# A change to a kernel

A Trainium2 kernel in raw Bass. Each change is traced through the code before it is run; then its result is given, and at the end why.

## The inputs

From the reference program:

~~~python
D_MODEL = 1024
BATCH = 1
SEQ = 512
DEPTH = 1
DEC_BATCH = 8
DEC_SEQ = 1
PAST_LEN = 4096
PAGE_SIZE = 128
CHUNK = 128
A_HEADS = 8
A_HEAD_DIM = D_MODEL // A_HEADS
A_WIDTH = A_HEADS * A_HEAD_DIM
B_HEAD_DIM = 64
B_HEADS = D_MODEL // B_HEAD_DIM
B_WIDTH = B_HEADS * B_HEAD_DIM
W_LORA = 64
A_LORA = 64
G_LORA = 128
SHIFT_WIDTH = 3 * B_WIDTH + W_LORA + A_LORA + G_LORA
OFF_U = 0
OFF_V = A_WIDTH
OFF_SHIFT = 2 * A_WIDTH
OFF_GATE_A = OFF_SHIFT + SHIFT_WIDTH
OFF_GATE_B = OFF_GATE_A + D_MODEL
IN_COLS = OFF_GATE_B + D_MODEL
N_GROUPS = 4
EXPERTS_PER_GROUP = 8
N_EXPERTS = N_GROUPS * EXPERTS_PER_GROUP
TOP_K = 2
D_EXPERT = 256
RMS_EPS = 1e-6
LN_EPS = 1e-5
GN_EPS = 64e-5
kernel_name = 'hybrid_sgu_rwkv7_hmoe_step'
~~~

The reference program's inputs, by name, type and shape:

~~~text
x_prompt: float32 [1, 512, 1024]
x_sample: float32 [8, 1, 1024]
state_wkv: float32 [1, 8, 16, 64, 64]
state_shift: float32 [1, 8, 3328]
norm_mix_w: float32 [1, 1024]
w_in: float32 [1, 1024, 7424]
sgu_ln_w: float32 [1, 8, 128]
sgu_ln_b: float32 [1, 8, 128]
sgu_w_s: float32 [1, 8, 128, 128]
sgu_b: float32 [1, 8, 128]
rwkv_mu: float32 [1, 3328]
w_lora_up: float32 [1, 64, 1024]
w_bias: float32 [1, 1024]
a_lora_up: float32 [1, 64, 1024]
a_bias: float32 [1, 1024]
g_lora_up: float32 [1, 128, 1024]
k_k: float32 [1, 1024]
k_a: float32 [1, 1024]
r_k: float32 [1, 16, 64]
lnx_w: float32 [1, 16, 64]
lnx_b: float32 [1, 16, 64]
proj_a: float32 [1, 1024, 1024]
proj_b: float32 [1, 1024, 1024]
w_out: float32 [1, 1024, 1024]
norm_ffn_w: float32 [1, 1024]
router_group: float32 [1, 1024, 4]
router_group_bias: float32 [1, 4]
router_expert: float32 [1, 1024, 32]
router_expert_bias: float32 [1, 32]
moe_w_gate: float32 [1, 32, 1024, 256]
moe_w_up: float32 [1, 32, 1024, 256]
moe_w_down: float32 [1, 32, 256, 1024]
norm_final_w: float32 [1024]
~~~

## The kernel

This version passes the check below. Parts that the changes do not touch are left out, as marked.

~~~python
import math
from collections import namedtuple
from contextlib import ExitStack
import concourse.bass as bass
from concourse import mybir
F32 = mybir.dt.float32
I32 = mybir.dt.int32
ALU = mybir.AluOpType
ACT = mybir.ActivationFunctionType
AX = mybir.AxisListType
P = 128
D = 1024
NK = D // P
TP = 512
TS = 8
T = TP + TS
TH = T // 2
NT = TP // P
HD = 64
NP = D // P
CH = 64
# ... lines 22 to 26 left out
OFF_SHIFT = 2 * D
SHIFT = 3 * D + 256
NSH = SHIFT // P
OFF_GA = OFF_SHIFT + SHIFT
OFF_GB = OFF_GA + D
NE = 32
# ... lines 33 to 35 left out
CAP = P // 2
# ... lines 37 to 49 left out
RKV = (1, 0, 2)
# ... lines 51 to 54 left out
    def __init__(self, eng, sem, base=0):
        self.eng, self.sem, self.n, self.base = eng, sem, 0, base
# ... lines 57 to 70 left out
        step.did(eng.scalar_tensor_tensor(out=t, in0=t, scalar=-0.5, in1=x, op0=ALU.mult, op1=ALU.mult))
        step.wait()
        step.did(eng.scalar_tensor_tensor(out=y, in0=t, scalar=1.5, in1=y, op0=ALU.add, op1=ALU.mult))
# ... lines 74 to 79 left out
    start, rows = VEC[name]
# ... lines 81 to 83 left out
    def sem(name):
        sems.append(nc.alloc_semaphore(name))
        return sems[-1]
# ... lines 87 to 95 left out
        step.did(eng.affine_select(out=view, in_=view, compare_op=op, fill=fill, base=base,
                                   pattern=pattern, channel_multiplier=cm))
# ... lines 98 to 111 left out
        rows = m.causal[HD * half:HD * (half + 1), :]
# ... lines 113 to 132 left out
    step.did(eng.scalar_tensor_tensor(out=out, in0=diff[:, :], scalar=mu, in1=cols[:, 1:T + 1],
                                      op0=ALU.mult, op1=ALU.add))
    step.wait()
def first_rows(eng, m, pair, own, sem):
    other = slice(HD, P) if own.start == 0 else slice(0, HD)
    which = own.start // HD
    first = m.cum[own, pair, 0:CH]
# ... lines 140 to 175 left out
    def do(ins):
        step.did(ins)
        step.wait()
# ... lines 179 to 187 left out
def product(eng, bank, w, x, first=True, last=True):
    for k in range(NK // 2):
        ins = eng.matmul(bank[:, 0:TH], w[:, k, :], x[:, k, :], start=(first and k == 0), stop=(last and k == NK // 2 - 1),
                         skip_group_check=True)
# ... lines 192 to 208 left out
def phase_inputs(nc, m, a):
    ctx, sb, ps, sem = open_phase(nc)
    with ctx:
# ... lines 212 to 214 left out
        before = [sb(f"rk_before{e}", [P, T]) for e in range(2)]
# ... lines 216 to 222 left out
        ms = sb("x_ms", [P, NT + 1])
# ... lines 224 to 227 left out
        rows = m.k_flat[:, 0:P]
# ... lines 229 to 309 left out
        def _(eng):
# ... lines 311 to 319 left out
            def load(s):
                first = OFF_SHIFT + RKV[s % 3] * D + s // 3 * 2 * P
# ... lines 322 to 340 left out
        def _(eng):
            def turn_x(at, j):
# ... lines 343 to 347 left out
                for h in range(2):
                    if at >= 2:
                        eng.wait_ge(s_xe, 2 * (at - 2) + h + 1)
                    for k in range(4):
                        kk = 4 * h + k
# ... lines 353 to 447 left out
        def _(eng):
# ... lines 449 to 465 left out
            def turned(s):
                eng.wait_ge(s_prod, 7 * s + 1)
                if s >= 2:
                    eng.wait_ge(s_mixed, 2 * (s - 2) + 2)
                eng.activation(cols[s % 2][0][:, late], bank_x[:, 0:TH], ACT.Copy).then_inc(s_t1, 1)
            for n in range(2):
                eng.wait_ge(s_lp, n + 1)
                eng.activation(split(xcols[:, n, 1:T + 1]), halves(psl[n]), ACT.Copy).then_inc(s_le, 1)
# ... lines 474 to 476 left out
                if n == 0:
                    eng.activation(m.lora_in[0:HD, :], xs[0:HD, 0, :], ACT.Tanh).then_inc(s_lora, 1)
                    eng.activation(m.lora_in[HD:P, :], xs[HD:P, 0, :], ACT.Copy).then_inc(s_lora, 1)
# ... lines 480 to 492 left out
            def kept_sums(p):
                eng.wait_ge(s_bo, p + 1)
                eng.activation(split(ta[p % 2][:, :]), halves(psz), ACT.Copy).then_inc(s_bo_read, 1)
# ... lines 496 to 521 left out
            def shifted(s, e):
                c = at_row(s % 3, s // 3 * 2 + e)
                mu, src = vec(m, "rwkv_mu")[:, c:c + 1], cols[s % 2][e]
# ... lines 525 to 531 left out
                eng.activation(before[e][:, 1:TP], src[:, 1:TP], ACT.Copy, scale=mu).then_inc(s_before, 1)
            def first_block(s):
                eng.wait_ge(s_prod, 7 * s + 3)
                eng.activation(cols[s % 2][0][:, early], bank_x[:, 0:TH], ACT.Copy).then_inc(s_xf, 1)
# ... lines 536 to 571 left out
        def _(eng):
            def root(first, last):
                at = slice(first, last)
                eng.wait_ge(s_sq, last)
                eng.tensor_scalar(ms[:, at], ms[:, at], 1.0 / D, RMS_EPS, ALU.mult, ALU.add).then_inc(s_ms, 1)
                eng.wait_ge(s_ms, 2 if first else 1)
                rsqrt(eng, Steps(eng, s_rstd, RSQRT_STEPS if first else 0), rstd[:, at], ms[:, at], half[:, at])
            def columns(at, j):
                n = P if j < NT else TS
                for h in range(2):
                    eng.wait_ge(s_xt, 2 * at + h + 1)
                    w = vec(m, "norm_mix_w")[:, 4 * h:4 * h + 4].unsqueeze(2).to_broadcast([P, 4, n])
                    src = psx[2 * (at % 2) + h][:, 0:4 * n].rearrange("p (k t) -> p k t", t=n)
                    eng.tensor_tensor(m.xT[:, 4 * h:4 * h + 4, j * P:j * P + n], src, w, ALU.mult).then_inc(s_xe, 1)
            eng.memset(ms[:, :], 1.0).then_inc(s_zero, 1)
# ... lines 587 to 764 left out
def load_uv(eng, m, a, slot, h):
    for n, off in enumerate((OFF_V, 0)):
        eng.dma_start(m.w_uv[:, slot, n], w_cols(a["w_in"], slice(h * P + off, h * P + off + P))).then_inc(m.s_uv[slot], 16)
def phase_chunks(nc, m, a):
    ctx, sb, ps, sem = open_phase(nc)
    with ctx:
# ... lines 771 to 792 left out
        s_mb, s_lk, s_nb, s_bkt, s_v_e, s_x1, s_z1, s_w_e, s_x_e, s_z_e, s_rh_e, s_u_e, s_y_e, s_st, s_s0 = \
            (pair_sems(n) for n in ("mb", "lk", "nb", "bkt", "v_e", "x1", "z1", "w_e", "x_e", "z_e", "rh_e", "u_e",
# ... lines 795 to 801 left out
        def b64(ap, at=0):
# ... lines 803 to 824 left out
        def _(eng):
# ... lines 826 to 840 left out
            def turn_x(c, g):
                eng.wait_ge(s_x1[g], c + 1)
                eng.wait_ge(s_mb[g], c + 1)
# ... lines 844 to 923 left out
            def new_y(c, g):
                mb = mbs[c % 2]
# ... lines 926 to 972 left out
        def _(eng):
# ... lines 974 to 981 left out
            for n, t in ((0, m.r), (2, m.k), (3, m.v), (4, m.kk), (5, m.br)):
                eng.activation(V[:, n, :].rearrange("p (b n) -> p b n", b=TS), t[:, :, TP:T].rearrange("p n b -> p b n"),
                               ACT.Copy).then_inc(s_lw, 1)
# ... lines 985 to 990 left out
            for c in range(NC):
                for g in range(G):
                    eng.wait_ge(s_zt[g], c + 1)
                    eng.activation(Z[:, grp(g), :], b64(bank[g][0]), ACT.Copy).then_inc(s_z1[g], 1)
                for g in range(G):
                    if c:
                        eng.wait_ge(s_st[g], c)
                        eng.wait_ge(s_y[g], c)
                        eng.activation(wv[lo, grp(g), 0, :], st[lo, grp(g), :], ACT.Copy).then_inc(s_s0[g], 1)
                for g in range(G):
                    eng.wait_ge(s_tk[g], c + 1)
                    eng.activation(bkt[:, grp(g), :], b4(bank[g][2]), ACT.Copy).then_inc(s_bkt[g], 1)
                eng.wait_ge(s_tb[1], c + 1)
                eng.activation(wv[hi, grp(1), 0, :], b64(bank[1][3])[hi], ACT.Copy).then_inc(s_v_e[1], 1)
                eng.activation(wv[lo, grp(1), 1, :], b64(bank[1][3])[lo], ACT.Copy).then_inc(s_v_e[1], 1)
                for lv in range(NL):
                    if lv < NL - 1:
                        for g in range(G):
                            eng.wait_ge(s_z[g], c * (NL - 1) + lv + 1)
                            eng.activation(Z[:, grp(g), :], b64(bank[g][2]), ACT.Copy).then_inc(s_z_e[g], 1)
                    if lv == 2:
                        for g in range(G):
                            eng.wait_ge(s_rhs[g], c + 1)
                            eng.activation(rh[:, grp(g), :], b64(bank[g][0]), ACT.Copy).then_inc(s_rh_e[g], 1)
                    for g in range(G):
                        eng.wait_ge(s_x[g], c * NL + lv + 1)
                        eng.activation(X[:, grp(g), :], b64(bank[g][3]), ACT.Copy).then_inc(s_x_e[g], 1)
                    if lv == 0 and c + 1 < NC:
                        exponentials(c + 1)
                    if lv == 3:
                        for g in range(G):
                            eng.wait_ge(s_ry[g], c + 1)
                            eng.activation(m.r[:, grp(g), tokens(c)], b64(bank[g][0], GP * HD), ACT.Copy).then_inc(s_rh_e[g], 1)
                for g in range(G):
                    eng.wait_ge(s_u[g], c + 1)
                    eng.activation(wv[lo, grp(g), 0, :], b64(bank[g][2])[lo], ACT.Copy).then_inc(s_u_e[g], 1)
            for g in range(G):
                eng.wait_ge(s_fin, g + 1)
                eng.activation(sto[:, grp(g), :], b4(bank[g][2])[0:HD], ACT.Copy).then_inc(s_sto, 1)
        @block.vector
        def _(eng):
            step = Steps(eng, s_step)
            def masked_n(c, g):
                eng.wait_ge(s_eo[g], c + 1)
                eng.tensor_tensor(mbs[c % 2][:, grp(g), :], b4(bank[g][0]),
                                  m.causal[:, :].unsqueeze(1).to_broadcast([P, GP, P]), ALU.mult).then_inc(s_mb[g], 1)
# ... lines 1037 to 1043 left out
            def new_state(c, g):
# ... lines 1045 to 1049 left out
                eng.tensor_tensor(st[:, grp(g), :], st[:, grp(g), :],
                                  running(c, CH, CH + 1)[:, grp(g), :].to_broadcast([P, GP, HD]), ALU.mult).then_inc(s_st[g], 1)
# ... lines 1052 to 1096 left out
        def _(eng):
            def with_diagonal(c, g):
                eng.wait_ge(s_mb[g], c + 1)
                eng.tensor_tensor(nb[:, grp(g), :], mbs[c % 2][:, grp(g), 0:CH],
                                  m.ident2[:, :].unsqueeze(1).to_broadcast([P, GP, CH]), ALU.add).then_inc(s_nb[g], 1)
# ... lines 1102 to 1104 left out
                eng.tensor_tensor(X[:, grp(g), :], nb[:, grp(g), :],
                                  m.levels[:, 0, :].unsqueeze(1).to_broadcast([P, GP, CH]), ALU.mult).then_inc(s_x1[g], 1)
# ... lines 1107 to 1155 left out
def phase_gating(nc, m, a):
    ctx, sb, ps, sem = open_phase(nc)
    with ctx:
# ... lines 1159 to 1197 left out
        def _(eng):
            for t, src in ((lnw, a["sgu_ln_w"]), (lnb, a["sgu_ln_b"])):
                eng.dma_start(t[:, :], row(src)).then_inc(s_row, 16)
# ... lines 1201 to 1219 left out
        def _(eng):
            def turn_v(h):
# ... lines 1222 to 1227 left out
                eng.transpose(psx[0:TS, 0:P], gv[:, h % 2, TP:T], m.ident[:, :]).then_inc(s_t, 1)
# ... lines 1229 to 1235 left out
            for h in range(NP + 1):
# ... lines 1237 to 1251 left out
                product(eng, bank_x, w.b21, x.a12, first=False).then_inc(m.s_hp, 1)
# ... lines 1253 to 1255 left out
                product(eng, bank_y, w.t3, x.s3, first=False, last=False).then_inc(m.s_hp, 1)
# ... lines 1257 to 1261 left out
                product(eng, bank_y, w.t4, x.a22, first=False).then_inc(m.s_hp, 1)
                eng.wait_ge(s_sum, sums + 3)
                product(eng, bank_w, w.b22, x.s4, first=False).then_inc(m.s_hp, 1)
# ... lines 1265 to 1290 left out
        def _(eng):
# ... lines 1292 to 1297 left out
            for h in range(NP + 1):
                func = ACT.Gelu_apprx_tanh if h < NP else ACT.Sigmoid
                eng.wait_ge(m.s_hp, 7 * h + 1)
                if 2 <= h < NP:
                    eng.wait_ge(s_t, h - 1)
                eng.activation(tile_a(h)[:, late], bank_x[:, 0:TH], ACT.Copy).then_inc(s_t1, 1)
# ... lines 1304 to 1312 left out
        def _(eng):
            step = Steps(eng, s_step)
            def do(ins):
                step.did(ins)
                step.wait()
# ... lines 1318 to 1337 left out
            def turned(c):
                return pst[:, c * P:(c + 1) * P] if c < NT else psx[0:TS, 0:P]
            def rows(c):
                return P if c < NT else TS
            def moments(h):
                eng.wait_ge(s_t, h + 1)
# ... lines 1344 to 1427 left out
def load_set(eng, m, a, i):
    kind, pair = GATES_AHEAD[i]
    stage_b, proj = pair >= NP // 2, kind == "branch"
    src = (a["proj_b"] if stage_b else a["proj_a"]) if proj else a["w_in"]
    first = (0 if proj else OFF_GB if stage_b else OFF_GA) + pair % (NP // 2) * 2 * P
    eng.dma_start(m.w_set[:, i % SETS], w_cols(src, slice(first, first + 2 * P))).then_inc(m.s_set[i % SETS], 16)
def phase_merge(nc, m, a):
    ctx, sb, ps, sem = open_phase(nc)
    with ctx:
# ... lines 1437 to 1449 left out
        turned, means, squares = psq[:, 0:HD], psq[:, HD:2 * HD], psq[:, 2 * HD:3 * HD]
        by_pair = lambda ap: ap.rearrange("p (n b) -> p n b", b=TS)
        (s_t1, s_sum, s_xg, s_xp, s_g, s_mul, s_mg, s_ws, s_m, s_yc, s_sq, s_v, s_var, s_l, s_og, s_ogs, s_ln, s_rs,
         s_yb, s_step, s_rows) = \
            (sem("m_" + n) for n in ("t1", "sum", "xg", "xp", "g", "mul", "mg", "ws", "m", "yc", "sq", "v", "var", "l",
                                     "og", "ogs", "ln", "rs", "yb", "step", "rows"))
        (s_yst, s_ysr, s_ms, s_ycs, s_sqs, s_vs, s_vars, s_lns, s_rss, s_ybs, s_cv, s_state) = \
            (sem("m_" + n) for n in ("yst", "ysr", "ms", "ycs", "sqs", "vs", "vars", "lns", "rss", "ybs", "cv", "state"))
# ... lines 1458 to 1501 left out
        def _(eng):
# ... lines 1503 to 1531 left out
            for i in range(1, n_sets):
# ... lines 1533 to 1557 left out
                product(eng, bank_x, w.b21, x.a12, first=False).then_inc(m.s_prod, 1)
# ... lines 1559 to 1563 left out
                product(eng, bank_y, w.t3, x.s3, first=False, last=False).then_inc(m.s_prod, 1)
# ... lines 1565 to 1574 left out
                product(eng, bank_y, w.t4, x.a22, first=False).then_inc(m.s_prod, 1)
# ... lines 1576 to 1580 left out
                product(eng, bank_w, w.b22, x.s4, first=False).then_inc(m.s_prod, 1)
# ... lines 1582 to 1589 left out
        def _(eng):
# ... lines 1591 to 1601 left out
            for i in range(1, n_sets):
# ... lines 1603 to 1610 left out
                eng.activation(dst[:, 0, late], bank_x[:, 0:TH], ACT.Copy).then_inc(s_t1, 1)
# ... lines 1612 to 1618 left out
                if p < NP:
# ... lines 1620 to 1622 left out
                    eng.activation(split(og[:, p % 3, :]), halves(psl), ACT.Copy).then_inc(s_og, 1)
                    eng.wait_ge(s_og, p + 1)
                    eng.activation(ogs[:, p, :], og[:, p % 3, TP:T], ACT.Copy).then_inc(s_ogs, 1)
# ... lines 1626 to 1640 left out
            def do(ins):
                step.did(ins)
                step.wait()
# ... lines 1644 to 1814 left out
    for n, src in enumerate((a["moe_w_gate"], a["moe_w_up"])):
# ... lines 1816 to 1822 left out
def phase_tail(nc, m, a):
    ctx, sb, ps, sem = open_phase(nc)
    NTT = NT + 1
    NL = NG + NE
    with ctx:
# ... lines 1828 to 1832 left out
        xn = sb("tl_xn", [P, NTT, D])
        ms = sb("tl_ms", [P, NTT])
# ... lines 1835 to 1847 left out
        member = sb("ro_member", [P, NTT, NE])
        rk = sb("ro_rk", [P, 2, NTT])
        gx = sb("ro_gx", [P, NTT, NG])
        need = sb("ro_need", [P, NE], I32)
# ... lines 1852 to 1861 left out
        xidx = sb("ex_xidx", [P, EXTRA + 1], I32)
        sidx = sb("ex_sidx", [P, NE + EXTRA], I32)
        gidx_now = sb("ex_gidx_now", [P, 1], I32)
# ... lines 1865 to 1870 stand in the diff
        psT = ps("tl_psT", [P, 2, 512])
        psC = ps("tl_psC", [P, 2, 512])
        psr, psl = psC[:, 0, :], psC[:, 1, :]
        pso = (psA, psB)
        psg = (psA[:, 0, :], psA[:, 1, :])
        psd = (psB[:, 0, :], psB[:, 1, :])
        psh = psr
        ranks_of = psl[:, 0:(NTT + 1) * NE].rearrange("p (t e) -> p t e", e=NE)
        totals = psl[:, NTT * NE:(NTT + 1) * NE]
        lists, lists_rs = psl[:, 256:256 + NE], psl[:, 256 + NE:256 + 2 * NE]
        lists_x, lists_x_rs = psl[:, 320:320 + EXTRA], psl[:, 320 + EXTRA:320 + 2 * EXTRA]
        turned_s = psr[:, 320:320 + NK * TS].rearrange("p (k t) -> p k t", t=TS)
        xnT = xnT_all[:, :].rearrange("p (b k t) -> p b k t", b=2, k=NK)
        w_parts = (m.w_out_lo, w_hi[:, :].rearrange("p (k c) -> p k c", c=D))
        xg = xn[:, 0:2, :]
        xgT = xn[:, 2:4, :].rearrange("p a (k s) -> p a k s", s=P)
        yo = xn[:, 4, :].rearrange("p (x c) -> p x c", x=2)
        slots, trial, marks = (t[:, NK * T - 2 * NE:NK * T] for t in m.wide)
        trial, marks = (t.rearrange("p (t e) -> p t e", e=NE) for t in (trial, marks))
# ... lines 1890 to 1896 stand in the diff
        at_list_x = to_x.rearrange("p (c t q) -> p c t q", c=2, q=2 * EXTRA)
        as_slot = lambda flat: flat.rearrange("p (n k f) -> p n k f", n=2, f=DE)
# ... lines 1899 to 1906 left out
        square_out = {0: xn[:, 1, :], NT: xn[:, 1, :], 1: xn[:, 2, :], 2: xn[:, 3, :], 3: xnT_all[:, 0:D]}
        s_x = [sem(f"o_in{j}") for j in range(NTT)]
        s_tok = [sem(f"o_tok{j}") for j in range(NTT)]
        s_keep = [sem(f"o_keep{j}") for j in range(NTT)]
# ... lines 1911 to 1919 stand in the diff
            (sem("e_" + n) for n in ("list", "list_x", "t", "xgT", "gu", "sg", "h", "ht", "hte", "d", "yo", "now", "gate",
                                     "gu_free", "d_free"))
# ... lines 1922 to 1924 left out
        size = [P] * NT + [TS]
        order = (0, NT, 1, 2, 3)
        at = {j: i for i, j in enumerate(order)}
        nth_of = {j: i + 1 for i, j in enumerate(order)}
        groups = ((0, NT), (1, 2), (3,))
        halves_of = (slice(0, CAP), slice(CAP, P))
# ... lines 1931 to 1934 left out
        def passes(eng):
            eng.wait_ge(s_passes, 1)
            return eng.value_load(m.passes[0:1, 0:1], min_val=1, max_val=EXTRA)
        @code.sync
        def _(eng):
# ... lines 1940 to 1949 left out
            eng.wait_ge(s_xn, nth_of[1])
# ... lines 1951 to 1961 left out
            eng.wait_ge(s_xn, NTT)
# ... lines 1963 to 1996 left out
        def _(eng):
            eng.iota(pr[:, :], [[-1, NE]], base=NE, channel_multiplier=0, allow_small_or_imprecise_dtypes=True).then_inc(s_io, 1)
            eng.iota(nth[:, :], [[1, EXTRA]], base=0, channel_multiplier=0, allow_small_or_imprecise_dtypes=True).then_inc(s_io, 1)
            eng.iota(slots, [[1, CAP]], base=0, channel_multiplier=0, allow_small_or_imprecise_dtypes=True).then_inc(s_io, 1)
            for j, i in at.items():
                eng.iota(val[:, :, i], [[PITCH, 2]], base=j * P - EMPTY, channel_multiplier=1,
                         allow_small_or_imprecise_dtypes=True).then_inc(s_io, 1)
            eng.memset(xidx[:, :], EMPTY).then_inc(s_io, 1)
            for t in (oh, rk, top, logits, member, pg):
                eng.memset(t[tuple([slice(None)] * len(t.shape))], 0.0).then_inc(s_io, 1)
            def gather(p):
                eng.indirect_dma_start(out=xg[:, p % 2, :], out_offset=None, in_=m.d_tok,
                                       in_offset=bass.IndirectOffsetOnAxis(ap=gidx[:, p:p + 1], axis=0),
                                       bounds_check=T - 1, oob_is_err=False).then_inc(s_in[p % 2], 16)
# ... lines 2011 to 2015 left out
                eng.wait_ge(s_yo, k + 1)
                scatter(k % 2, sidx[:, k:k + 1])
# ... lines 2018 to 2026 stand in the diff
                eng.wait_ge(s_t, p + 1)
                if p + 2 <= NE // 2:
                    if p + 2 == NE // 2:
                        eng.wait_ge(s_list_x, 1)
                    gather(p + 2)
# ... lines 2032 to 2035 left out
            n = passes(eng)
            with eng.Fori(0, n) as q:
                eng.wait_ge(s_now, q * 2 + 1)
                eng.sem_inc(s_gate, 1)
                eng.indirect_dma_start(out=xg[0:CAP, 0, :], out_offset=None, in_=m.d_tok,
                                       in_offset=bass.IndirectOffsetOnAxis(ap=gidx_now[0:CAP, 0:1], axis=0),
                                       bounds_check=T - 1, oob_is_err=False).then_inc(s_in[0], 16)
                eng.wait_ge(s_now, q * 2 + 2)
# ... lines 2044 to 2050 stand in the diff
                w = w_parts[part]
                for h in range(2):
                    for k in range(NK // 2):
                        last = eng.matmul(pso[j % 2][:, h, :], m.mg[:, part * NK // 2 + k, j * P:(j + 1) * P],
                                          w[:, k, h * 512:(h + 1) * 512],
                                          start=(part == 0 and k == 0), stop=(part == 1 and k == NK // 2 - 1),
                                          skip_group_check=(j == 0))
                last.then_inc((s_lo, s_o)[part], 1)
            def out_sample():
                for part, w in enumerate(w_parts):
                    for k in range(NK // 2):
                        for q in range(4):
                            last = eng.matmul(psl[32 * q:32 * q + TS, 0:256], m.mg[:, part * NK // 2 + k, TP:T],
                                              w[:, k, q * 256:(q + 1) * 256], start=(part == 0 and k == 0),
                                              stop=(part == 1 and k == NK // 2 - 1), tile_position=(0, 32 * q),
                                              skip_group_check=True)
# ... lines 2067 to 2084 left out
            def scores(j):
# ... lines 2086 to 2090 left out
                for k in range(NK):
                    last = eng.matmul(psr[0:size[j], j * NL:(j + 1) * NL], xnT[:, j % 2, k, :] if j < NT else xnTs[:, k, :],
                                      m.rt[:, k, :], start=(k == 0), stop=(k == NK - 1))
                return last
            def rank_tile(j):
                n, i = size[j], at[j]
                return eng.matmul(ranks_of[:, i, :], m.below[0:n, :], member[0:n, i, :], start=(i == 0), stop=False,
                                  skip_group_check=True)
            def count_tile(j):
                n, i = size[j], at[j]
# ... lines 2101 to 2106 stand in the diff
                    for rows in halves_of:
                        last = eng.matmul(psl[rows, 256:256 + 2 * NE], at_slot[0:n, at[j], c, :], at_list[0:n, at[j], c, :],
                                          start=False, stop=False, skip_group_check=True)
# ... lines 2110 to 2129 left out
            eng.wait_ge(s_mb, 1)
            rank_tile(0)
            count_tile(0)
            rank_tile(NT).then_inc(s_rank, 1)
            scores(2).then_inc(s_r, 1)
            out_part(3, 1)
            eng.wait_ge(s_slot, 1)
            count_tile(NT)
            list_tile(0)
            list_tile(NT)
# ... lines 2140 to 2151 stand in the diff
            last.then_inc(s_listed, 1)
            eng.wait_ge(s_list, 2)
            count_tile(3).then_inc(s_tot, 1)
            def turn(at):
                for kk in range(NK):
                    last = eng.transpose(psT[:, kk // 4, (kk % 4) * P:(kk % 4 + 1) * P], xg[:, at, kk * P:(kk + 1) * P],
                                         m.ident[:, :])
                last.then_inc(s_t, 1)
            def gate_up(x, at, slots_of, out):
                w = m.wgu[x].rearrange("p n k (h f) -> p k n h f", h=2)
                for kk in range(NK):
                    for h, rows in enumerate(halves_of):
                        last = eng.matmul(psg[out][rows, 0:DE].rearrange("s (n f) -> s n f", n=2),
                                          xgT[:, at, kk, slots_of], w[:, kk, :, h, :], start=(kk == 0), stop=(kk == NK - 1))
# ... lines 2166 to 2168 left out
            def down(x, out):
                for kk in range(DE // P):
                    for h, rows in enumerate(halves_of):
                        last = eng.matmul(psd[out][rows, :], hT[:, out, kk, :], m.wd[x][:, kk, h * 512:(h + 1) * 512],
# ... lines 2173 to 2180 stand in the diff
                eng.wait_ge(s_hte, k + 1)
                eng.wait_ge(m.s_down[k % DOWNS], 16 * (k // DOWNS + 1))
                if k >= 2:
                    eng.wait_ge(s_yo, k - 1)
# ... lines 2185 to 2198 stand in the diff
                eng.wait_ge(s_h, k + 1)
                if k:
                    eng.wait_ge(s_hte, k)
                turn_h(k % 2)
                if k == 4:
                    eng.wait_ge(s_over, 1)
                    for j in range(NTT):
                        for c in range(2):
                            for rows in halves_of:
                                last = eng.matmul(psl[rows, 320:320 + 2 * EXTRA], at_slot_x[0:size[j], c, at[j], :],
                                                  at_list_x[0:size[j], c, at[j], :],
                                                  start=False, stop=False, skip_group_check=True)
                    last.then_inc(s_listed_x, 1)
            down_block(NE - 1)
            n = passes(eng)
            with eng.Fori(0, n) as q:
                eng.wait_ge(s_xgT, q * 2 + (NE + 2))
# ... lines 2216 to 2219 left out
                eng.wait_ge(s_hte, q + NE)
                turn_h(0)
                eng.wait_ge(s_hte, q + (NE + 1))
# ... lines 2223 to 2229 stand in the diff
                    eng.matmul(ps2[:, h, :], m.ident[:, :], fx[:, j, h * 512:(h + 1) * 512], start=True, stop=False,
                               skip_group_check=True)
            def combined(ps2, j):
                eng.wait_ge(s_fy[j], 16)
                for c in range(2):
                    for h in range(2):
                        last = eng.matmul(ps2[:, h, :], diag[:, j // 2, c, :], fy[j // 2][:, j % 2, c, h * 512:(h + 1) * 512],
                                          start=False, stop=(c == 1), skip_group_check=True)
# ... lines 2238 to 2240 left out
            kept(psA, 0)
            eng.wait_ge(s_xgT, n * 2 + (NE + 2))
            kept(psT, 2)
# ... lines 2244 to 2246 left out
        def _(eng):
            def square(j):
# ... lines 2249 to 2252 left out
                eng.activation(square_out[j][0:n, :], x2(j), ACT.Square, accum_out=ms[0:n, i - 1:i]).then_inc(s_sq, 1)
            def store(j):
                n, i = size[j], nth_of[j]
                eng.wait_ge(s_xn, i)
                eng.dma_start(m.d_tok[j * P:j * P + n, :], xn[0:n, j, :]).then_inc(s_tok[j], 16)
                eng.dma_start(m.d_x2[j * P:j * P + n, :], x2(j)).then_inc(s_keep[j], 16)
            def evacuate(j, half, s_from, s_to):
# ... lines 2260 to 2262 left out
                eng.activation(xnT[:, j % 2, 4 * half:4 * half + 4, :], psT[:, half, :].rearrange("p (k t) -> p k t", t=P),
                               ACT.Copy).then_inc(s_to, 1)
# ... lines 2265 to 2277 left out
            evacuate(2, 1, s_t2, s_te2)
            eng.wait_ge(s_r, 2)
            square(3)
# ... lines 2281 to 2305 stand in the diff
                hidden(k % 2)
            n = passes(eng)
            with eng.Fori(0, n) as q:
# ... lines 2309 to 2314 left out
                eng.wait_ge(s_t, q + (NE // 2 + 2))
                rows(0)
            def square_final(i, src, r):
                eng.activation(junk[0:r, i % 2, :], src, ACT.Square, accum_out=fms[0:r, i:i + 1]).then_inc(s_fsq, 1)
# ... lines 2319 to 2334 left out
        def _(eng):
            step = Steps(eng, s_step)
            def do(ins):
                step.did(ins)
                step.wait()
            eng.memset(fms[:, :], 1.0)
            eng.memset(ms[:, :], 1.0).then_inc(s_zero, 1)
# ... lines 2342 to 2361 left out
            def weighted(j):
                n = size[j]
                eng.wait_ge(s_x2, nth_of[j])
                eng.tensor_tensor(xn[0:n, j, :].rearrange("s (k p) -> s p k", p=P), x2(j).rearrange("s (p k) -> s p k", k=NK),
                                  gf[0:n, :].rearrange("s (p k) -> s p k", k=NK), ALU.mult).then_inc(s_xn, 1)
            def choose(group):
                first, count = at[group[0]], len(group)
                here = slice(first, first + count)
# ... lines 2370 to 2376 left out
                eng.wait_ge(s_lg, first + count)
                w32, b4, b32, most = trial[:, 0:count, :], q4[:, 0:count, :], marks[:, 0:count, :], mx[:, 0:count]
                def pick(src, best, order_of, scratch, width, out, op):
                    full = [P, count, width]
                    do(eng.tensor_reduce(best, src, AX.X, ALU.max))
                    if count == 1:
                        do(eng.scalar_tensor_tensor(out=scratch[:, 0, :], in0=src[:, 0, :], scalar=best, in1=order_of,
                                                    op0=ALU.is_ge, op1=ALU.mult))
                    else:
                        do(eng.tensor_tensor(scratch, src, best.unsqueeze(2).to_broadcast(full), ALU.is_ge))
                        do(eng.tensor_tensor(scratch, scratch, order_of.unsqueeze(1).to_broadcast(full), ALU.mult))
                    do(eng.tensor_reduce(most, scratch, AX.X, ALU.max))
                    do(eng.tensor_tensor(out, scratch, most.unsqueeze(2).to_broadcast(full), op))
# ... lines 2390 to 2399 left out
                eng.tensor_tensor(member[:, here, :], oh[:, 0, here, :], oh[:, 1, here, :], ALU.add).then_inc(s_mb, 1)
# ... lines 2401 to 2403 left out
                for i in range(first, first + count):
                    step.did(eng.tensor_scalar(at_list[:, i, :, NE:2 * NE], oh[:, :, i, :], rstd[:, i:i + 1], None, ALU.mult))
            def place(first, last):
                count = last - first
                there = slice(first, last)
                for c in range(2):
                    step.did(eng.tensor_tensor(mine[:, 0:count, c, :], oh[:, c, there, :], ranks_of[:, there, :], ALU.mult))
                step.wait()
                do(eng.tensor_reduce(rk[:, :, there].rearrange("p c t -> p t c"), mine[:, 0:count, :, :], AX.X, ALU.add))
                full = [P, 2, CAP]
                for i in range(first, last):
                    last_one = eng.tensor_tensor(at_slot[:, i, :, :], slots.unsqueeze(1).to_broadcast(full),
                                                 rk[:, :, i].unsqueeze(2).to_broadcast(full), ALU.is_equal)
                    if i + 1 < last:
# ... lines 2418 to 2423 stand in the diff
            add(0)
            weighted(0)
# ... lines 2426 to 2433 left out
            eng.wait_ge(s_io, 15)
            eng.wait_ge(s_keep[NT], 16)
            eng.wait_ge(s_tok[NT], 16)
# ... lines 2437 to 2441 left out
            eng.wait_ge(s_rank, 1)
            place(0, 2)
            eng.wait_ge(s_r, 2)
            choose(groups[1])
# ... lines 2446 to 2455 stand in the diff
            step.wait()
            eng.tensor_scalar(gidx[:, 0:NE // 2], gidx[:, 0:NE // 2], -1 - PITCH, None, ALU.bitwise_and).then_inc(s_list, 1)
            eng.tensor_tensor(gx[:, :, :], logits[:, :, 0:NG], pg[:, :].unsqueeze(2).to_broadcast([P, NTT, NG]), ALU.subtract)\
               .then_inc(s_d, 1)
            eng.tensor_tensor(top[:, 1, :], top[:, 1, :], top[:, 0, :], ALU.subtract).then_inc(s_e, 1)
            for h, rows in enumerate(halves_of):
                step.did(eng.tensor_scalar(sidx[rows, 0:NE], lists[rows, :], 2.0, float(2 * EMPTY + h), ALU.mult, ALU.add))
            step.did(eng.tensor_copy(slot_rs[:, 0:NE], lists_rs))
            step.wait()
# ... lines 2465 to 2472 stand in the diff
            def result(out):
                eng.tensor_copy(yo[:, out, :], psd[out]).then_inc(s_yo, 1)
# ... lines 2475 to 2481 left out
            def weights():
                eng.wait_ge(s_exp, 2)
# ... lines 2484 to 2487 left out
            def extras():
                shift = CAP.bit_length() - 1
                eng.wait_ge(s_need, 1)
# ... lines 2491 to 2499 left out
                eng.sem_inc(s_passes, 1)
            def overflow_lists():
# ... lines 2502 to 2515 left out
                do(eng.tensor_tensor(at_list_x[:, :, :, 0:EXTRA], flags, val[:, :, :].unsqueeze(3).to_broadcast(lists16), ALU.mult))
                for c in range(2):
                    do(eng.tensor_tensor(flags[:, c], flags[:, c], rstd[:, :].unsqueeze(2).to_broadcast([P, NTT, EXTRA]), ALU.mult))
                slots64 = [P, 2, NTT, CAP]
                do(eng.tensor_tensor(at_slot_x, slots.unsqueeze(1).unsqueeze(1).to_broadcast(slots64),
                                     spot[:, :, :].unsqueeze(3).to_broadcast(slots64), ALU.is_equal))
                eng.sem_inc(s_over, 1)
            def extra_indices():
                eng.wait_ge(s_listed_x, 1)
# ... lines 2525 to 2527 left out
                    step.did(eng.tensor_scalar(sidx[rows, NE:NE + EXTRA], lists_x[rows, :], 2.0, float(2 * EMPTY + h),
                                               ALU.mult, ALU.add))
# ... lines 2530 to 2544 stand in the diff
                    extras()
                if k == 1:
# ... lines 2547 to 2555 left out
            n = passes(eng)
            with eng.Fori(0, n) as q:
                eng.tensor_copy(rs_now[:, :], slot_rs[:, bass.ds(q + NE, 1)])
                eng.tensor_copy(gidx_now[0:CAP, :], xidx[0:CAP, bass.ds(q + 1, 1)]).then_inc(s_now, 1)
# ... lines 2560 to 2562 left out
                eng.wait_ge(s_down, q + (NE + 1))
                eng.wait_ge(s_y[0], q * 16 + NE // 2 * 16)
                eng.tensor_copy(sidx_now[:, :], sidx[:, bass.ds(q + NE, 1)]).then_inc(s_now, 1)
# ... lines 2566 to 2572 stand in the diff
                eng.wait_ge(s_fy[j], 16)
                for c in range(2):
                    y = fy[j // 2][:, j % 2, c, :] if j < NT else fys[0:TS, c, :]
# ... lines 2576 to 2580 left out
            def scaled(i, src, dst, gain):
                n = size[final[i]]
                eng.scalar_tensor_tensor(out=dst, in0=src, scalar=rstd[0:n, i:i + 1], in1=gain, op0=ALU.mult, op1=ALU.mult)\
# ... lines 2584 to 2611 left out
def build(nc, a):
# ... lines 2613 to 2621 left out
    whole, sb = scope()
    with whole:
# ... lines 2624 to 2639 left out
        m.passes = sb("passes", [P, 2], I32)
# ... lines 2641 to 2646 left out
        mixer, sb = scope()
        with mixer:
# ... lines 2649 to 2696 left out
            m.psA = across.enter_context(nc.psum_tensor("tl_psA", [P, 2, 512], F32))
            phase_merge(nc, m, a)
        late, sb = scope()
# ... lines 2700 to 2722 left out
~~~

## The check

Each version is built for the chip and then run in the instruction-level simulator with its race detector on. The run must end, and the outputs must be finite and agree with the reference within bounds. A version can fail by a data race, a semaphore race, a deadlock, NaN or inf, wrong values, a read of memory that it has not written, or a refusal by the build. The simulator fills memory that was never written with NaN and refuses most reads of bytes that still belong to an earlier tile. The race detector takes semaphore waits and drains, with what follows from them, as order. Queue order serves between TensorE's matmuls and transposes, except in the row-tile case below; on another engine it does not order a compute instruction's write after an earlier compute instruction's read, whatever the distance. It also counts as data races, when nothing orders them, two engines on one PSUM bank and 32-partition quadrant, reads included; two matmuls from different row tiles of one tiling mode into one bank and quadrant; and two Pool instructions in which different Q7 cores both read or both write the same 16 partitions, the cores being counted from each operand's start partition. A wait on an engine's compute instruction covers its earlier compute instructions. Most reads of SBUF or PSUM bytes last written under another tensor's name are refused, padding included.

## Change 1, to the kernel above

~~~diff
--- before.py
+++ after.py
@@ -1865,6 +1865,10 @@
         sidx_now = sb("ex_sidx_now", [P, 1], I32)
         sg = sb("ex_sg", [P, 2, P])
         hT = sb("ex_hT", [P, 2, DE // P, CAP])
+        lists_in = sb("ro_lists_in", [P, 4 * NTT * NE])
+        picked = sb("ro_picked", [P, 2, P])
+        want = sb("ro_want", [P, NTT, 2])
+        warm = sb("ex_warm", [P, 1])
         fms = sb("fi_ms", [P, NTT])
         psA = m.psA
         psB = m.psv
@@ -1890,7 +1894,9 @@
         mine = sg[:, :, :].rearrange("p n s -> p (n s)")[:, 0:6 * NE].rearrange("p (t c e) -> p t c e", c=2, e=NE)
         to_slot, to_x = x2s[:, 0:2 * NTT * CAP], x2s[:, 2 * NTT * CAP:2 * NTT * (CAP + NE)]
         at_slot = to_slot.rearrange("p (t c s) -> p t c s", c=2, s=CAP)
-        at_list = xn[:, 4, 0:4 * NTT * NE].rearrange("p (t c e) -> p t c e", c=2, e=2 * NE)
+        early_picked = hT[:, :, :, :].rearrange("p x k s -> p x (k s)")
+        picks = (early_picked[:, 0, :], early_picked[:, 1, :], picked[:, 0, :], picked[:, 1, :], early_picked[:, 0, :])
+        at_list = lists_in[:, :].rearrange("p (t c e) -> p t c e", c=2, e=2 * NE)
         past = to_slot[:, 0:EXTRA * NE].rearrange("p (q e) -> p q e", e=NE)
         at_slot_x = to_slot.rearrange("p (c t s) -> p c t s", c=2, s=CAP)
         work = to_x.rearrange("p (c t e) -> p c t e", c=2, e=NE)
@@ -1911,9 +1917,9 @@
         (s_w, s_o, s_os, s_lo, s_x2, s_sq, s_ms, s_xn, s_t1, s_t2, s_ts, s_te, s_te2, s_tes, s_r, s_lg, s_rts, s_zero,
          s_step) = (sem("o_" + n) for n in ("w", "o", "os", "lo", "x2", "sq", "ms", "xn", "t1", "t2", "ts", "te", "te2",
                                             "tes", "r", "lg", "rts", "zero", "step"))
-        s_io, s_mb, s_rank, s_slot, s_tot, s_listed, s_need, s_over, s_listed_x, s_d, s_e, s_exp, s_passes = \
-            (sem("g_" + n) for n in ("io", "mb", "rank", "slot", "tot", "listed", "need", "over", "listed_x", "d", "e",
-                                     "exp", "passes"))
+        s_io, s_mb, s_rank, s_pick, s_slot, s_tot, s_listed, s_need, s_over, s_listed_x, s_d, s_e, s_exp, s_passes = \
+            (sem("g_" + n) for n in ("io", "mb", "rank", "pick", "slot", "tot", "listed", "need", "over", "listed_x", "d",
+                                     "e", "exp", "passes"))
         s_in = [sem(f"e_x{n}") for n in range(2)]
         s_y = [sem(f"e_y{n}") for n in range(2)]
         (s_list, s_list_x, s_t, s_xgT, s_gu, s_sg, s_h, s_ht, s_hte, s_down, s_yo, s_now, s_gate, s_gu_free, s_d_free) = \
@@ -2018,9 +2024,8 @@
             for j in range(NTT):
                 eng.wait_ge(s_tok[j], 16)
             eng.wait_ge(s_list, 1)
-            gather(0)
+            eng.wait_ge(s_t, 1)
             gather(1)
-            eng.wait_ge(s_t, 1)
             gather(2)
             eng.wait_ge(s_list, 2)
             for p in range(1, NE // 2 + 1):
@@ -2044,7 +2049,7 @@
                 eng.wait_ge(s_yo, q + (NE + 1))
                 eng.sem_inc(s_gate, 1)
                 scatter(0, sidx_now[:, 0:1])
-            eng.wait_ge(s_in[0], n * 16 + (NE // 4 + 1) * 16)
+            eng.wait_ge(s_in[0], n * 16 + NE // 4 * 16)
         @code.tensor
         def _(eng):
             def out_part(j, part):
@@ -2101,6 +2106,12 @@
                 return eng.matmul(ranks_of[:, i + 1:NTT + 1, :], m.ones[0:n, :],
                                   member[0:n, i, :].unsqueeze(1).to_broadcast([n, NTT - i, NE]), start=False, stop=False,
                                   skip_group_check=True)
+            def first_rows_of(j):
+                n = size[j]
+                for kk in range(NK):
+                    last = eng.matmul(psA[:, kk // 4, (kk % 4) * P:(kk % 4 + 1) * P], xn[0:n, j, kk * P:(kk + 1) * P],
+                                      picks[at[j]][0:n, :], start=(j == 0), stop=(j == 3), skip_group_check=True)
+                return last
             def list_tile(j):
                 n = size[j]
                 for c in range(2):
@@ -2140,12 +2151,20 @@
             eng.wait_ge(s_mb, 2)
             for j in (1, 2):
                 rank_tile(j)
-                count_tile(j)
+                last = count_tile(j)
+            last.then_inc(s_rank, 1)
             turn_tile(3)
             eng.wait_ge(s_lg, 4)
             scores(3).then_inc(s_r, 1)
+            eng.wait_ge(s_xn, NTT)
+            eng.wait_ge(s_pick, 2)
+            for j in (0, NT, 1):
+                first_rows_of(j)
             eng.wait_ge(s_mb, 3)
             rank_tile(3).then_inc(s_rank, 1)
+            first_rows_of(2)
+            eng.wait_ge(s_pick, 3)
+            first_rows_of(3).then_inc(s_t, 1)
             eng.wait_ge(s_slot, 2)
             for j in (1, 2, 3):
                 last = list_tile(j)
@@ -2173,8 +2192,8 @@
                                           start=(kk == 0), stop=(kk == DE // P - 1))
                 last.then_inc(s_down, 1)
             def turn_pair(p):
-                eng.wait_ge(s_in[p % 2], 16 * (p // 2 + 1))
-                if p:
+                eng.wait_ge(s_in[p % 2], 16 * (p // 2 + p % 2))
+                if p > 1:
                     eng.wait_ge(s_xgT, 2 * p)
                 turn(p % 2)
             def down_block(k):
@@ -2185,14 +2204,13 @@
                 down(k % DOWNS, k % 2)
             eng.wait_ge(s_te, NT)
             eng.wait_ge(s_te2, NT)
-            turn_pair(0)
             for k in range(NE):
                 eng.wait_ge(s_xgT, 2 * (k // 2) + 2)
                 eng.wait_ge(m.s_gate_up[k % SLOTS], 32 * (k // SLOTS + 1))
                 if k >= 2:
                     eng.wait_ge(s_h, k - 1)
                 gate_up(k % SLOTS, k // 2 % 2, halves_of[k % 2], k % 2)
-                if k % 2 == 0:
+                if k % 2:
                     turn_pair(k // 2 + 1)
                 if k:
                     down_block(k - 1)
@@ -2223,7 +2241,7 @@
                 eng.wait_ge(m.s_down[SPARE_D], q * 16 + (NE // DOWNS + 1) * 16)
                 eng.wait_ge(s_yo, q + NE)
                 down(SPARE_D, 0)
-                eng.wait_ge(s_in[0], q * 16 + (NE // 4 + 2) * 16)
+                eng.wait_ge(s_in[0], q * 16 + (NE // 4 + 1) * 16)
                 turn(0)
             def kept(ps2, j):
                 for h in range(2):
@@ -2281,25 +2299,26 @@
             evacuate(3, 0, s_t1, s_te)
             evacuate(3, 1, s_t2, s_te2)
             store(3)
+            def rows(at, src=psT):
+                eng.activation(xgT[:, at, 0:4, :], src[:, 0, :].rearrange("p (k s) -> p k s", s=P), ACT.Copy).then_inc(s_xgT, 1)
+            eng.wait_ge(s_t, 1)
+            rows(0, psA)
             eng.wait_ge(s_d, 1)
             eng.activation(gx[:, :, :], gx[:, :, :], ACT.Exp).then_inc(s_exp, 1)
             eng.wait_ge(s_e, 1)
             eng.activation(top[:, 1, :], top[:, 1, :], ACT.Exp).then_inc(s_exp, 1)
-            def rows(at):
-                eng.activation(xgT[:, at, 0:4, :], psT[:, 0, :].rearrange("p (k s) -> p k s", s=P), ACT.Copy).then_inc(s_xgT, 1)
+            eng.activation(warm[:, :], ms[:, 0:1], ACT.Silu)
             def silu(out, scale):
                 eng.activation(sg[:, out, :], psg[out][:, 0:P], ACT.Silu, scale=scale).then_inc(s_sg, 1)
             def hidden(out):
                 eng.activation(hT[:, out, :, :], psh[:, 0:P].rearrange("p (k s) -> p k s", s=CAP), ACT.Copy).then_inc(s_hte, 1)
-            eng.wait_ge(s_t, 1)
-            rows(0)
             eng.wait_ge(s_list, 2)
             for k in range(NE):
                 eng.wait_ge(s_gu, k + 1)
                 silu(k % 2, slot_rs[:, k:k + 1])
                 if k == 26:
                     eng.sem_inc(s_gu_free, 1)
-                if k % 2 == 0:
+                if k % 2:
                     eng.wait_ge(s_t, k // 2 + 2)
                     rows((k // 2 + 1) % 2)
                 eng.wait_ge(s_ht, k + 1)
@@ -2418,6 +2437,19 @@
                         step.did(last_one)
                 step.wait()
                 last_one.then_inc(s_slot, 1)
+            def pick(first, last):
+                here = slice(first, last)
+                do(eng.scalar_tensor_tensor(out=want[:, here, :], in0=ranks_of[:, here, 0:2], scalar=1.0, in1=member[:, here, 0:2],
+                                            op0=ALU.add, op1=ALU.mult))
+                for i in range(first, last, 2):
+                    count = min(2, last - i)
+                    full = [P, 2 * count, CAP]
+                    out = (picked if i == 2 else early_picked)[:, 0:count, :].rearrange("p i (e s) -> p (i e) s", e=2)
+                    ranks = want[:, i:i + count, :].rearrange("p i e -> p (i e)").unsqueeze(2).to_broadcast(full)
+                    eng.scalar_tensor_tensor(out=out, in0=slots.unsqueeze(1).to_broadcast(full), scalar=1.0, in1=ranks,
+                                             op0=ALU.add, op1=ALU.is_equal).then_inc(s_pick, 1)
+            def turned(at, src=psT):
+                eng.tensor_copy(xgT[:, at, 4:8, :], src[:, 1, :].rearrange("p (k s) -> p k s", s=P)).then_inc(s_xgT, 1)
             eng.wait_ge(m.s_rt, 80)
             eng.tensor_tensor(m.rt[:, :, :], m.rt[:, :, :], vec(m, "norm_ffn_w").unsqueeze(2).to_broadcast([P, NK, NL]),
                               ALU.mult).then_inc(s_rts, 1)
@@ -2446,10 +2478,15 @@
             add(3)
             weighted(3)
             stats(4, NTT)
+            eng.wait_ge(s_rank, 2)
+            pick(0, 4)
             eng.wait_ge(s_r, 3)
             choose(groups[2])
-            eng.wait_ge(s_rank, 2)
+            eng.wait_ge(s_rank, 3)
+            pick(4, NTT)
             place(2, NTT)
+            eng.wait_ge(s_t, 1)
+            turned(0, psA)
             eng.wait_ge(s_listed, 1)
             for h, rows in enumerate(halves_of):
                 step.did(eng.tensor_scalar(gidx[rows, 0:NE // 2], lists[rows, h::2], float(EMPTY), None, ALU.add))
@@ -2465,8 +2502,6 @@
             eng.sem_inc(s_list, 1)
             eng.wait_ge(s_tot, 1)
             eng.tensor_scalar(need[:, :], totals, float(CAP - 1), None, ALU.add).then_inc(s_need, 1)
-            def rows(at):
-                eng.tensor_copy(xgT[:, at, 4:8, :], psT[:, 1, :].rearrange("p (k s) -> p k s", s=P)).then_inc(s_xgT, 1)
             def product(out, scale):
                 eng.scalar_tensor_tensor(out=sg[:, out, :], in0=psg[out][:, P:2 * P], scalar=scale, in1=sg[:, out, :],
                                          op0=ALU.mult, op1=ALU.mult).then_inc(s_h, 1)
@@ -2530,15 +2565,13 @@
                 step.wait()
                 do(eng.tensor_scalar(xidx[:, 0:EXTRA], xidx[:, 0:EXTRA], -1 - PITCH, None, ALU.bitwise_and))
                 eng.tensor_copy(gidx[:, NE // 2:NE // 2 + 1], xidx[:, 0:1]).then_inc(s_list_x, 1)
-            eng.wait_ge(s_t, 1)
-            rows(0)
             weights()
             for k in range(NE):
                 eng.wait_ge(s_sg, k + 1)
                 product(k % 2, slot_rs[:, k:k + 1])
-                if k % 2 == 0:
+                if k % 2:
                     eng.wait_ge(s_t, k // 2 + 2)
-                    rows((k // 2 + 1) % 2)
+                    turned((k // 2 + 1) % 2)
                 if k:
                     result_block(k - 1)
                 if k == 0:
@@ -2566,7 +2599,7 @@
                 result(0)
                 eng.sem_inc(s_d_free, 1)
                 eng.wait_ge(s_t, q + (NE // 2 + 2))
-                rows(0)
+                turned(0)
             def sum_up(j):
                 n = size[j]
                 dst = fx[:, j, :] if j < NT else fxs
~~~

### Trace

1. Hunks in order.
   - 1865: four new SBUF tensors, `lists_in`, `picked`, `want`, `warm`.
   - 1890: `at_list` moves from `xn[:, 4]` to `lists_in`; `picks` views `hT` and `picked`.
   - 1911: semaphore `s_pick`.
   - 2018/2044: Pool drops `gather(0)`, waits `s_t` 1 before `gather(1)`, and the last `s_in[0]` count falls by 16.
   - 2101/2140: `first_rows_of` writes psA; `s_rank` gains an increment.
   - 2173/2185/2223: `turn_pair` counts change, and pairs turn at odd k.
   - 2281: ACT `rows(0, psA)` comes early, plus a `warm` Silu.
   - 2418/2446: DVE `pick` and `turned(0, psA)`.
   - 2465/2530/2566: `rows` becomes `turned`, at odd k.

2. Semaphore counts. `s_rank` reaches 1 at `rank_tile(NT)`, 2 at `count_tile(2)` and 3 at `rank_tile(3)`; DVE waits 1, 2, 3. `s_pick`: `pick(0, 4)` runs i=0 and i=2, giving 2; `pick(4, NTT)` gives 3. PE waits 2, then 3. These agree.

3. Gathers. `s_in[0]` now receives p=2,4,...,16, which is 8 increments. `turn_pair(2)` waits 16*(1+0)=16, and `turn_pair(16)` waits 128. `s_in[1]`: p=1 waits 16*(0+1)=16, p=3 waits 32. The first pass of the extra loop waits (8+1)*16=144, the ninth gather. The final wait n*16+128 also fits.

4. `s_t`: `first_rows_of(3)` gives 1 and `turn_pair(p)` gives p+1. At k=1 ACT and DVE wait `1//2+2`=2, at k=15 they wait 9, at k=31 they wait 17. The extra loop waits q+18. PE at k=2 needs `s_xgT` 4, which comes from the k=1 copies. Pool's `gather(p+2)` at p=1 waits `s_t` 2. `gather(1)` needs `s_list` 1 and `s_t` 1, neither of which depends on it. No cycle shows.

5. Does PE overwrite ranks while DVE picks? `pick(0, 4)` reads psl. PE meanwhile turns tile 3 into psT, scores into psr and fills psA. The next psl write, `rank_tile(3)`, waits `s_mb` 3, which DVE raises in `choose(groups[2])` after the pick. For `pick(4, NTT)` and `place`, the next psl write waits `s_slot` 2. Closed.

6. `early_picked[:, 0]` is rewritten by `pick(4, NTT)`, after `s_rank` 3. PE issued that increment after `first_rows_of(0)`, the reader, and the Trainium skill's TensorE page states that matmuls complete in program order. Closed. `want` is written through `do`, which waits before its reader. The pick compares (rank+1)*member with slot+1, so non-members give 0 and never match. The operand shapes [P, 4, 64] and [P, 2, 64] match their outputs.

7. psA reuse. `out_part` used psA for tiles 0 and 2. PE waits `s_xn` NTT, after DVE's `add(3)` and thus after `add(2)`. `gate_up` for k=0 writes psA only after `s_xgT` 2, when both copies are done. ACT reads bank 0 and DVE bank 1, so they do not collide. Closed.

8. Does the accumulation in psA hold? `start=(j == 0)` is passed for all eight kk, four of them per bank. At j=0, kk=0 starts columns 0-127, kk=1 starts 128-255, then 256-383 and 384-511. The Trainium skill's PSUM page states that a `first_mm` matmul clears the written bits of the whole 2 KiB bank on the quadrants it writes. After kk=3 only columns 384-511 still have bits set. `first_rows_of(NT)` comes next with start false: kk=0,1,2 find clear bits and overwrite, and only kk=3 adds. The same happens in bank 1. Tile 0's rows for experts 0 and 1 therefore lose six of their eight chunks and become zeros there. By contrast `rank_tile` starts once at i=0 and its other groups in the bank use start false. `gate_up`'s interleaved starts lie on separate quadrants. Wrong values follow on every schedule that reaches the end.

9. Who else still uses the bytes of `xgT[:, 0]`? `xgT = xn[:, 2:4, :]...`, so `rows(0, psA)` writes `xn[:, 2, 0:512]` and `turned(0, psA)` writes `xn[:, 2, 512:1024]`. PE's reads of xn finish before `s_t` 1. `store(2)` is also a reader: `eng.dma_start(m.d_tok[...], xn[0:n, j, :]).then_inc(s_tok[j], 16)`.

10. Is that DMA ordered before those writes? Formerly the path was Pool's loop `eng.wait_ge(s_tok[j], 16)`, then `gather(0)`, `s_in[0]`, `turn_pair(0)`, `s_t` 1, `rows(0)`. With `gather(0)` gone, `s_t` 1 comes from `first_rows_of(3)`, whose waits are `s_xn`, `s_pick`, `s_mb`, `s_lg` and the like. None of them follows `s_tok[2]`. DVE's visible wait is only `s_tok[NT]`. ACT issued the DMA itself, but the Trainium skill's DMA page gives the completion semaphore as the ordering an author has, so issuing it earlier on that queue orders nothing. Pool's loop over `s_tok` still stands, but its next effect is `gather(1)`, which itself waits for `s_t` 1, so it cannot protect the first copies.

11. Could a left-out line close it? `store(2)` can only run after `s_xn` 4, so a wait on `s_tok[2]` would have to sit late. DVE's main sequence from `choose(groups[1])` to `turned(0, psA)` is printed, apart from helper interiors; ACT's runs straight from `store(3)` to `s_t` 1 and `rows(0, psA)`. The interiors of `choose` and `evacuate` are partly left out and cannot be settled. The printed lines leave the DMA read and the two writes unordered.

12. Other xn slots. `gather(1)` writes `xn[:, 1]` and `gather(2)` writes `xn[:, 0]`, after all `s_tok` and `s_t` 1. `xgT[:, 1]` at k=1 needs `turn_pair(1)`, hence `gather(1)`, hence all `s_tok`. `yo` in `xn[:, 4]` comes after `s_down`, after PE's reads. These close. `warm` reads `ms`, complete by `s_e`. The growth is about 3.6 KB per partition, and the total cannot be formed.

13. Forecast: two faults stand. The first met is the copy into `xn[:, 2]` with no wait on `s_tok[2]`, which the race detector should report during the run. The repeated start flag in psA is certain from the printed lines but appears only when outputs are compared. The race ranks first, with wrong values as the alternative if a left-out line waits for that store.

Verdict before the run: it fails with a data race (chance of passing: 3 in 100).

### Result

The version failed with a data race.

~~~text
RaceCondition: Single-core race (core 0)
WRITE(tl_xn) without proper synchronization with prior op READ(tl_xn) that updates o_tok2 to 16, but this WRITE only waited on o_tok2 >= 0 since its last clear or decrement (115 increments before that are not counted). The prior op is SDMA packets on HWDGE queue of Activation (qActDynamicHW) engines 0,1,2,3,4,5,6,7,8,9,10,11,12,13,14,15 (#12 on engine 0).
Prior Instruction I-11613 : ACT DMACopy wait:S[o_xn]>=4 out=[dt.float32@d_tok_set+262144:[[1024, 128], [1, 1024]]] in=[dt.float32@tl_xn_set+2048:[[5120, 128], [1, 1024]]] queue=qActDynamicHW mode=Copy oob_is_err=True cce_op=AluOpType.bypass single_packet=False ant_dge_precooked=True  update:S[o_tok2]+=16
Current Instruction I-12114 : DVE TensorCopy wait:S[e_t]>=1 out=[dt.float32@tl_xn_set+2560:[[5120, 128], [1, 512]]] in=[dt.float32@tl_psA_set+512:[[1024, 128], [1, 512]]]  update:S[e_xgT]++1
~~~

## Trying a fix

Steps 9 to 11 found it: the message's prior READ waits `s_xn` 4 and raises `o_tok2`, so it is `store(2)` on `xn[:, 2]`; the WRITE is `turned(0, psA)`. One PE wait before `first_rows_of(3)` covers both copies through `s_t` 1. Step 8's repeated start is mended too.

~~~diff
--- before.py
+++ after.py
@@ -2111,5 +2111,6 @@
                 for kk in range(NK):
                     last = eng.matmul(psA[:, kk // 4, (kk % 4) * P:(kk % 4 + 1) * P], xn[0:n, j, kk * P:(kk + 1) * P],
-                                      picks[at[j]][0:n, :], start=(j == 0), stop=(j == 3), skip_group_check=True)
+                                      picks[at[j]][0:n, :], start=(j == 0 and kk % 4 == 0), stop=(j == 3),
+                                      skip_group_check=True)
                 return last
             def list_tile(j):
@@ -2165,4 +2166,5 @@
             first_rows_of(2)
             eng.wait_ge(s_pick, 3)
+            eng.wait_ge(s_tok[2], 16)
             first_rows_of(3).then_inc(s_t, 1)
             eng.wait_ge(s_slot, 2)
~~~

The matmul that raises `s_t` 1 now follows the landing of `store(2)`, so the ACT and DVE copies into `xn[:, 2]` both follow its read. ACT issues that store before its own wait on `s_t`, so a cycle is unlikely. One start per psA bank clears the bits once; the other columns overwrite, then add. No count or space changes. The main risk is a further fault that the race hid, in a left-out line or in the shifted pair schedule. Chance of passing: 82 in 100.

The patched version passed the check.

The run confirms that the reported race is gone and that no other failure shows; the patched version was not run on a chip. The wait cures the fault. It gives up the overlap of `store(2)` with `first_rows_of(3)` and the TensorE work behind it, more than the two copies alone need. The start-flag hunk was not tested alone, so the run does not prove it. The call of `store(2)` stands in a left-out line; that the patched run ended shows that ACT does not hold it back behind its wait on `s_t` 1, since PE now needs that store before it raises `s_t`.

## Why change 1 failed

The message shows a write ordered after no increment of `o_tok2`. The deciding rule is in the Trainium skill's DMA page: the ordering an author has after a DMA is its completion semaphore, at the full count. Before the change, Pool's waits on every `s_tok[j]` stood ahead of `gather(0)`, whose data `turn_pair(0)` needed before the copies. A chip could store overwritten values in `d_tok` if the DMA were late; not run.

The trace in hindsight. The forecast was right, by the real cause. Steps 9 and 10 decided it. The result settles step 11's doubt about left-out waits for the DVE copy; for the ACT copy no message was shown.

The second fault is that of step 8. The failing version stopped at the race, and the patched version has one start per bank, so no printed run shows that the check would have found wrong values. They also need tile 0 to hold tokens that chose expert 0 or 1, and the routing is not printed. The PSUM page's rule, clearing the whole 2 KiB bank, still predicts that such tokens of tile 0 lose six of their eight chunks on a chip; not run.

To carry over. When a change takes a link out of a chain of waits, list the completions that the old chain carried, those of DMAs that only read on-chip bytes included, and check that each access which still relies on one is ordered after it by another path.
